# Four PSUM banks for the norm transposes, and a shorter routing sequence on the Vector engine

A Trainium2 kernel in raw Bass, reviewed for correctness before it was run.

## The reference

~~~python
import math
import jax, jax.numpy as jnp
from jax import lax
import numpy as np
D_MODEL = 1024
BATCH = 1
SEQ = 512
DEPTH = 2
CHUNK = 64
EPS = 1e-6
MASK_VALUE = -1e30
A_HEADS = 16
A_KV_HEADS = 2
A_GROUP = A_HEADS // A_KV_HEADS
A_HEAD_DIM = 64
A_WINDOW = 128
A_PREV_CHUNKS = A_WINDOW // CHUNK - 1
A_BAND = (A_PREV_CHUNKS + 1) * CHUNK
R_HEADS = 4
R_QK_DIM = 256
R_V_DIM = 256
R_ROPE_BASE = 10000.0
REL_BUCKETS = 32
REL_MAX_DIST = 128
N_GROUPS = 4
EXPERTS_PER_GROUP = 8
N_EXPERTS = N_GROUPS * EXPERTS_PER_GROUP
TOP_K = 2
D_EXPERT = 512
MOE_BLOCK = 128
IN_WIDTHS = (A_HEADS * A_HEAD_DIM, A_KV_HEADS * A_HEAD_DIM, A_KV_HEADS * A_HEAD_DIM,
             R_HEADS * R_QK_DIM, R_HEADS * R_QK_DIM, R_HEADS * R_V_DIM, R_HEADS * R_V_DIM,
             D_MODEL, D_MODEL)
IN_SPLITS = tuple(int(s) for s in np.cumsum(IN_WIDTHS)[:-1])
IN_TOTAL = int(sum(IN_WIDTHS))
kernel_name = "hybrid_swa_retention_hmoe_block"
def rms_norm(x, g):
    xf = x.astype(jnp.float32)
    y = xf * lax.rsqrt(jnp.mean(xf * xf, axis=-1, keepdims=True) + EPS)
    return (y * g.astype(jnp.float32)).astype(x.dtype)
def rel_bucket(rel):
    half = REL_BUCKETS // 2
    max_exact = half // 2
    offset = jnp.where(rel > 0, half, 0)
    n = jnp.abs(rel)
    nf = jnp.maximum(n, 1).astype(jnp.float32)
    large = max_exact + (jnp.log(nf / max_exact) / math.log(REL_MAX_DIST / max_exact)
                         * (half - max_exact)).astype(jnp.int32)
    large = jnp.minimum(large, half - 1)
    return offset + jnp.where(n < max_exact, n, large)
def rel_bias_band(table):
    n = jnp.arange(CHUNK)[:, None]
    m = jnp.arange(A_BAND)[None, :]
    buckets = rel_bucket(m - A_PREV_CHUNKS * CHUNK - n)
    return jnp.transpose(table[buckets], (2, 0, 1))
def band(xc):
    nc = xc.shape[1]
    xp = jnp.pad(xc, ((0, 0), (A_PREV_CHUNKS, 0), (0, 0), (0, 0), (0, 0)))
    return jnp.concatenate([xp[:, j:j + nc] for j in range(A_PREV_CHUNKS + 1)], axis=2)
def sliding_attention(q, k, v, q_gain, k_gain, sinks, bias):
    bsz, s = q.shape[0], q.shape[1]
    nc = s // CHUNK
    q = rms_norm(q, q_gain)
    k = rms_norm(k, k_gain)
    qc = q.reshape(bsz, nc, CHUNK, A_KV_HEADS, A_GROUP, A_HEAD_DIM)
    kb = band(k.reshape(bsz, nc, CHUNK, A_KV_HEADS, A_HEAD_DIM))
    vb = band(v.reshape(bsz, nc, CHUNK, A_KV_HEADS, A_HEAD_DIM))
    logits = jnp.einsum('bcqgrd,bckgd->bgrcqk', qc, kb,
                        preferred_element_type=jnp.float32) * (A_HEAD_DIM ** -0.5)
    logits = logits + bias.astype(jnp.float32).reshape(A_KV_HEADS, A_GROUP, CHUNK, A_BAND)[None, :, :, None]
    key_pos = jnp.arange(nc)[:, None] * CHUNK + jnp.arange(A_BAND)[None, :] - A_PREV_CHUNKS * CHUNK
    valid = (key_pos >= 0)[None, None, None, :, None, :]
    logits = jnp.where(valid, logits, MASK_VALUE)
    sink = sinks.astype(jnp.float32).reshape(A_KV_HEADS, A_GROUP)[None, :, :, None, None, None]
    mx = jnp.maximum(jnp.max(logits, axis=-1, keepdims=True), sink)
    p = jnp.exp(logits - mx)
    probs = p / (jnp.sum(p, axis=-1, keepdims=True) + jnp.exp(sink - mx))
    out = jnp.einsum('bgrcqk,bckgd->bcqgrd', probs.astype(v.dtype), vb)
    return out.reshape(bsz, s, A_HEADS * A_HEAD_DIM)
def rotary(x, pos):
    half = x.shape[-1] // 2
    inv = 1.0 / (R_ROPE_BASE ** jnp.linspace(0.0, 1.0, half, dtype=jnp.float32))
    ang = pos[:, None] * inv[None, :]
    cos = jnp.cos(ang)[None, :, None, :]
    sin = jnp.sin(ang)[None, :, None, :]
    x1, x2 = x[..., :half], x[..., half:]
    return jnp.concatenate([x1 * cos - x2 * sin, x1 * sin + x2 * cos], axis=-1)
def retention(q, k, v, g):
    bsz, s = q.shape[0], q.shape[1]
    nc = s // CHUNK
    dtype = v.dtype
    pos = jnp.arange(s, dtype=jnp.float32)
    q = rotary(q.astype(jnp.float32), pos)
    k = rotary(k.astype(jnp.float32), pos) * (R_QK_DIM ** -0.5)
    v = v.astype(jnp.float32)
    log_gamma = jnp.log(1.0 - 2.0 ** (-5.0 - jnp.arange(R_HEADS, dtype=jnp.float32)))
    n = jnp.arange(CHUNK, dtype=jnp.float32)
    inner_decay = jnp.exp(log_gamma[:, None, None] * jnp.abs(n[:, None] - n[None, :]))
    query_decay = jnp.exp(log_gamma[:, None] * (n + 1.0))
    key_decay = jnp.exp(log_gamma[:, None] * (CHUNK - 1.0 - n))
    chunk_decay = jnp.exp(log_gamma * CHUNK)
    def to_chunks(t):
        return jnp.transpose(t.reshape(bsz, nc, CHUNK, R_HEADS, t.shape[-1]), (1, 0, 3, 2, 4))
    def step(state, xs):
        qi, ki, vi = xs
        scores = jnp.einsum('bhnd,bhmd->bhnm', qi, ki) * inner_decay[None]
        out = (jnp.einsum('bhnm,bhme->bhne', scores, vi)
               + jnp.einsum('bhnd,bhde->bhne', qi, state) * query_decay[None, :, :, None])
        state = (state * chunk_decay[None, :, None, None]
                 + jnp.einsum('bhmd,bhme->bhde', ki * key_decay[None, :, :, None], vi))
        return state, out
    state0 = jnp.zeros((bsz, R_HEADS, R_QK_DIM, R_V_DIM), jnp.float32)
    _, oc = lax.scan(step, state0, (to_chunks(q), to_chunks(k), to_chunks(v)))
    o = jnp.transpose(oc, (1, 0, 3, 2, 4)).reshape(bsz, s, R_HEADS, R_V_DIM)
    o = o * lax.rsqrt(jnp.mean(o * o, axis=-1, keepdims=True) + EPS)
    o = o.reshape(bsz, s, R_HEADS * R_V_DIM) * jax.nn.silu(g.astype(jnp.float32))
    return o.astype(dtype)
def mixer_layer(x, norm_g, w_in, q_gain, k_gain, sinks, w_br_a, w_br_b, w_out, bias):
    bsz, s, _ = x.shape
    h = rms_norm(x, norm_g)
    proj = h @ w_in
    aq, ak, av, rq, rk, rv, rg, gate_a, gate_b = jnp.split(proj, IN_SPLITS, axis=-1)
    ya = sliding_attention(aq.reshape(bsz, s, A_HEADS, A_HEAD_DIM),
                           ak.reshape(bsz, s, A_KV_HEADS, A_HEAD_DIM),
                           av.reshape(bsz, s, A_KV_HEADS, A_HEAD_DIM),
                           q_gain, k_gain, sinks, bias) @ w_br_a
    yb = retention(rq.reshape(bsz, s, R_HEADS, R_QK_DIM),
                   rk.reshape(bsz, s, R_HEADS, R_QK_DIM),
                   rv.reshape(bsz, s, R_HEADS, R_V_DIM), rg) @ w_br_b
    merged = jax.nn.sigmoid(gate_a) * ya + jax.nn.sigmoid(gate_b) * yb
    return x + merged @ w_out
def hier_moe(x, norm_g, w_rg, w_re, w_gate, w_up, w_down):
    bsz, s, d = x.shape
    t = bsz * s
    h = rms_norm(x, norm_g).reshape(t, d)
    g_prob = jax.nn.softmax((h @ w_rg).astype(jnp.float32), axis=-1)
    g_idx = jnp.argmax(g_prob, axis=-1)
    g_w = jnp.max(g_prob, axis=-1, keepdims=True)
    e_logits = (h @ w_re).astype(jnp.float32).reshape(t, N_GROUPS, EXPERTS_PER_GROUP)
    e_logits = e_logits[jnp.arange(t), g_idx]
    e_w, e_idx = lax.top_k(jax.nn.softmax(e_logits, axis=-1), TOP_K)
    e_w = e_w / jnp.sum(e_w, axis=-1, keepdims=True)
    weights = g_w * e_w
    expert = g_idx[:, None] * EXPERTS_PER_GROUP + e_idx
    a = t * TOP_K
    flat_e = expert.reshape(a).astype(jnp.int32)
    flat_tok = jnp.arange(a, dtype=jnp.int32) // TOP_K
    flat_w = weights.reshape(a)
    order = jnp.argsort(flat_e)
    se = flat_e[order]
    counts = jnp.bincount(flat_e, length=N_EXPERTS)
    padded = ((counts + MOE_BLOCK - 1) // MOE_BLOCK) * MOE_BLOCK
    pend = jnp.cumsum(padded)
    pstart = pend - padded
    start = jnp.cumsum(counts) - counts
    dest = pstart[se] + jnp.arange(a, dtype=jnp.int32) - start[se]
    nb = (a + N_EXPERTS * (MOE_BLOCK - 1) + MOE_BLOCK - 1) // MOE_BLOCK
    buf = nb * MOE_BLOCK
    buf_tok = jnp.zeros((buf,), jnp.int32).at[dest].set(flat_tok[order])
    buf_w = jnp.zeros((buf,), jnp.float32).at[dest].set(flat_w[order])
    block_e = jnp.clip(jnp.searchsorted(pend, jnp.arange(nb) * MOE_BLOCK, side='right'), 0, N_EXPERTS - 1)
    xb = h[buf_tok].reshape(nb, MOE_BLOCK, d)
    def expert_block(args):
        xblk, e = args
        return (jax.nn.silu(xblk @ w_gate[e]) * (xblk @ w_up[e])) @ w_down[e]
    yb = lax.map(expert_block, (xb, block_e)).reshape(buf, d)
    y = jax.ops.segment_sum(yb.astype(jnp.float32) * buf_w[:, None], buf_tok, num_segments=t)
    return x + y.reshape(bsz, s, d).astype(x.dtype)
def setup_inputs(seed: int = 0) -> dict:
    key = jax.random.key(seed)
    ks = jax.random.split(key, 18)
    def nrm(k, shape, scale):
        return jax.random.normal(k, shape, jnp.float32) * scale
    a_w = A_HEADS * A_HEAD_DIM
    r_w = R_HEADS * R_V_DIM
    return {
        "x": nrm(ks[0], (BATCH, SEQ, D_MODEL), 1.0),
        "rel_bias": nrm(ks[1], (REL_BUCKETS, A_HEADS), 0.5),
        "mix_norm": 1.0 + nrm(ks[2], (DEPTH, D_MODEL), 0.02),
        "w_in": nrm(ks[3], (DEPTH, D_MODEL, IN_TOTAL), D_MODEL ** -0.5),
        "q_norm": 1.0 + nrm(ks[4], (DEPTH, A_HEAD_DIM), 0.02),
        "k_norm": 1.0 + nrm(ks[5], (DEPTH, A_HEAD_DIM), 0.02),
        "sinks": nrm(ks[6], (DEPTH, A_HEADS), 0.5),
        "w_branch_a": nrm(ks[7], (DEPTH, a_w, D_MODEL), a_w ** -0.5),
        "w_branch_b": nrm(ks[8], (DEPTH, r_w, D_MODEL), r_w ** -0.5),
        "w_out": nrm(ks[9], (DEPTH, D_MODEL, D_MODEL), D_MODEL ** -0.5),
        "ffn_norm": 1.0 + nrm(ks[10], (DEPTH, D_MODEL), 0.02),
        "w_router_group": nrm(ks[11], (DEPTH, D_MODEL, N_GROUPS), D_MODEL ** -0.5),
        "w_router_expert": nrm(ks[12], (DEPTH, D_MODEL, N_EXPERTS), D_MODEL ** -0.5),
        "w_gate": nrm(ks[13], (DEPTH, N_EXPERTS, D_MODEL, D_EXPERT), D_MODEL ** -0.5),
        "w_up": nrm(ks[14], (DEPTH, N_EXPERTS, D_MODEL, D_EXPERT), D_MODEL ** -0.5),
        "w_down": nrm(ks[15], (DEPTH, N_EXPERTS, D_EXPERT, D_MODEL), D_EXPERT ** -0.5),
    }
def reference(x, rel_bias, mix_norm, w_in, q_norm, k_norm, sinks, w_branch_a, w_branch_b,
              w_out, ffn_norm, w_router_group, w_router_expert, w_gate, w_up, w_down):
    bias = rel_bias_band(rel_bias)
    for l in range(DEPTH):
        x = mixer_layer(x, mix_norm[l], w_in[l], q_norm[l], k_norm[l], sinks[l],
                        w_branch_a[l], w_branch_b[l], w_out[l], bias)
        x = hier_moe(x, ffn_norm[l], w_router_group[l], w_router_expert[l],
                     w_gate[l], w_up[l], w_down[l])
    return x
_drawn_inputs = setup_inputs
def setup_inputs(seed=0):
    import zlib
    import numpy as np
    out = dict(_drawn_inputs(seed))
    spreads = {}
    factors = {'q_norm': 3.197, 'k_norm': 3.043, 'sinks': 37.024}
    for name, (base, spread) in spreads.items():
        noise = np.random.default_rng([zlib.crc32(name.encode()), seed]).standard_normal(out[name].shape)
        drawn = base * np.exp(spread * noise) if base else spread * noise
        out[name] = __import__('jax').numpy.asarray(drawn.astype(out[name].dtype))
    for name, factor in factors.items():
        out[name] = (out[name] * factor).astype(out[name].dtype)
    return out
~~~

## The kernel before

This version passed the check below.

Parts that the change does not touch are left out, as marked.

~~~python
from contextlib import ExitStack
import numpy as np
import concourse.bass as bass
from concourse import mybir
F32 = mybir.dt.float32
I32 = mybir.dt.int32
U32 = mybir.dt.uint32
F32R = mybir.dt.float32r
BF16 = mybir.dt.bfloat16
ALU = mybir.AluOpType
ACT = mybir.ActivationFunctionType
AX = mybir.AxisListType.X
P = 128
D = 1024
T = 512
DEPTH = 2
KD = D // P
NT = T // P
CHUNK = 64
BAND = 2 * CHUNK
HEADS, KV, HD = 16, 2, 64
RH, RD = 4, 256
BUCKETS = 32
NG, NE, F = 4, 32, 512
KF = F // P
BLK = 64
MAXBLK = NE + (2 * T - NE) // BLK + 1
EPS = 1e-6
BIG = 1e30
AQ, AK, AV, RQ, RK, RV, RG, GA, GB = 0, 1024, 1152, 1280, 2304, 3328, 4352, 5376, 6400
NREL = 192
CONSTS = [("ident", P), ("ones", P), ("upper", P), ("blk64", P), ("cos", T), ("sin", T),
          ("decay", RH * T), ("iota4", NT * NG), ("iota32", NE), ("group32", NE), ("iota64", BLK),
          ("upper64", NE)]
COFF = {}
# ... lines 36 to 39 left out
NCONST = _o
def shape_constants():
# ... lines 42 to 68 left out
    put("iota4", np.tile(np.arange(NG, dtype=np.float32) + 8, NT)[None, :].repeat(P, 0))
    put("iota32", np.arange(NE, dtype=np.float32)[None, :].repeat(P, 0))
    put("group32", (np.arange(NE) // (NE // NG)).astype(np.float32)[None, :].repeat(P, 0))
    put("iota64", np.arange(BLK, dtype=np.float32)[None, :].repeat(P, 0))
    j = np.arange(NE)
    put("upper64", (j[:, None] < j[None, :]).astype(np.float32) * BLK)
    return c, onehot
def tile_plan():
    plan = [("norm", i, None) for i in range(KD)]
    plan += [("ak", i, 0) for i in range(2)] + [("av", 2, 0)]
    plan += [("aq", 0, 1), ("vturn", 0, None), ("vturn", 1, None)] + [("aq", i, 1 + i // 4) for i in range(1, 8)]
    chunk = 3
    for g in range(2):
        for kind in ("rq", "rk", "rv", "rg"):
            plan += [(kind, 4 * g + i, chunk) for i in range(4)]
            chunk += 1
        plan += [("ga" if g == 0 else "bra", i, chunk + i // 4) for i in range(8)]
        chunk += 2
    for c in range(2):
        plan += [("gb", 4 * c + i, chunk) for i in range(4)]
        plan += [("brb", 4 * c + i, chunk + 1) for i in range(4)]
        chunk += 2
    plan += [("wo", i, chunk) for i in range(4)]
    for t in range(NT):
        plan += [("wo", 4 + t, chunk + 1)]
        if t >= 1:
            plan += [("norm2", 2 * (t - 1), None), ("norm2", 2 * (t - 1) + 1, None)]
    plan += [("norm2", 2 * (NT - 1), None), ("norm2", 2 * (NT - 1) + 1, None)]
    chunk += 2
    return plan, chunk
PLAN, NCH = tile_plan()
NTILE = len(PLAN)
assert NCH == 21
NB_PJ = 2
BANK_USES = [len(range(b, NTILE, NB_PJ)) for b in range(NB_PJ)]
QK_TILES = [n for n, (k, _, _) in enumerate(PLAN) if k in ("ak", "aq")]
MEAN_AT = {next(r for r in range(n + 1, NTILE) if PLAN[r][2] is not None): m
           for m, n in enumerate(QK_TILES)}
FIRST_R = max(MEAN_AT) + 1
UNITS = NT * HEADS // 2
RET_AT = {}
for _g, _k in enumerate(("ga", "bra")):
    _s = [n for n, (k, _, _) in enumerate(PLAN) if k == _k][0]
    for _i in range(8):
        RET_AT[_s + _i] = (2 * _g + _i // 4, _i % 4)
ST_OFF = [0, 512, 896, 1152]
RS_PARTS = [[0], [1], [2, 3]]
RV_CHUNKS = {c for k, _, c in PLAN if k == "rv"}
SPLIT = ("aq", "ak", "av", "rq", "rk", "rv", "rg", "ga", "gb")
def split_plan():
    tasks, last = [], [None] * 4
    for n, (kind, i, ch) in enumerate(PLAN):
        if kind not in SPLIT:
            continue
        if kind != "rv" or i % 4 == 0:
            for q in ([i % 4] if kind != "rv" else range(4)):
                at = n - 2 if last[q] is None else max(last[q], n - 2)
                end = at == n - 1 and last[q] == at and PLAN[at][0] == "rv"
                tasks.append((ch, q, n, at - end, end, last[q]))
        for q in ([i % 4] if kind != "rv" else range(4)):
            last[q] = n
    return tasks
TASKS = split_plan()
assert [t[3:5] for t in TASKS] == sorted(t[3:5] for t in TASKS)
SLOT_MIX = [10, 10, 0]
SLOT_USES = [s + NE // 2 for s in SLOT_MIX] + [NE // 2] * 3
def chunk_use(ch):
    return (ch + 1) // 2
DVE_LINKS = 294
CHUNK_END = [max(n for n, (_, _, c) in enumerate(PLAN) if c == i) + 1 for i in range(NCH)]
def mixer_chunk_source(i):
    cols = {1: AQ, 2: AQ + 512}
    order = {3: RQ, 4: RK, 5: RV, 6: RG, 7: GA, 8: GA + 512, 9: RQ + 512, 10: RK + 512, 11: RV + 512,
             12: RG + 512}
    cols.update(order)
    if i in cols:
        return "in", cols[i]
    return {13: ("bra", 0), 14: ("bra", 512), 15: ("in", GB), 16: ("brb", 0), 17: ("in", GB + 512),
            18: ("brb", 512), 19: ("out", 0), 20: ("out", 512)}[i]
def program(nc, x, rel_bias, mix_norm, w_in, q_norm, k_norm, sinks, w_branch_a, w_branch_b, w_out,
            ffn_norm, w_router_group, w_router_expert, w_gate, w_up, w_down, consts, onehot, out):
    ybuf = nc.dram_tensor("results_by_slot", (MAXBLK * BLK, D), F32, kind="Internal").ap()
    rel_dram = nc.dram_tensor("relative_bias", (HEADS, CHUNK, NREL), F32, kind="Internal").ap()
    ctx = ExitStack()
    with ctx:
        place = {}
        def sb(name, shape, dt=F32):
            place[name] = -(-nc.sbuf_base // 32) * 32
            return ctx.enter_context(nc.sbuf_tensor(name, shape, dt))
        def as_r(name, shape):
            return nc.alloc_sbuf_tensor_at(name + "_r", shape, F32R, offset=place[name])
        def sem(name):
            return ctx.enter_context(nc.semaphore(name))
        X = sb("X", [P, NT, D])
# ... lines 163 to 170 left out
        ST = sb("ST", [P, 1280])
# ... lines 172 to 179 left out
        S = sb("S", [P, 2, 2, BAND])
        PT = sb("PT", [P, 2, 2, BAND])
# ... lines 182 to 184 left out
        AA = sb("AA", [P, NT, NE], BF16)
# ... lines 186 to 189 left out
        bank = [ctx.enter_context(nc.psum_tensor(f"bank{i}", [P, 512], F32)) for i in range(8)]
# ... lines 191 to 194 left out
        def gathered(t, k):
            rows = (merged, hT)[t // 2][:, 4 * (t % 2) + 2 * k:4 * (t % 2) + 2 * k + 2, :]
            return rows.rearrange("p a t -> p (a t)")
        merged2 = rkv.rearrange("p (k t) -> p k t", t=T)
        X_r, hT_r, ring_r = as_r("X", [P, NT, D]), as_r("hT", [P, KD, T]), as_r("ring", [P, 3, 4096])
# ... lines 200 to 208 left out
        def split_part(c, q):
            w, w_r, hi = slots[c % 2], ring_r[:, c % 2, :], high_parts[q]
            if c in RV_CHUNKS:
                return w[:, 1024 * q:1024 * (q + 1)], w_r[:, 1024 * q:1024 * (q + 1)], hi
            w, w_r = (v.rearrange("p (k n) -> p k n", k=KD)[:, :, q * P:(q + 1) * P] for v in (w, w_r))
            return w, w_r, hi.rearrange("p (k n) -> p k n", k=KD)
        slot4 = [s.rearrange("p (k n) -> p k n", k=KF) for s in slots]
        sgb = rg
        gains = rg[:, :, :].rearrange("p (a b) t -> p a (b t)", a=2)
        xrow, yrow = hT[:, 0, :], hT[:, 1, :]
        xTe = hT[:, 2, :].rearrange("q (j h r) -> q j h r", j=4, h=2)
        act_s, act_g = hT[:, 3, 0:256], hT[:, 3, 256:512]
        act_T = hT[:, 4, 0:256].rearrange("q (j h r) -> q j h r", j=2, h=2)
        sel = PT[:, 0, :, :].rearrange("p a b -> p (a b)").rearrange("p (t s) -> p t s", t=NT)
        seq = [ST[:, 256 * k:256 * (k + 1)].rearrange("p (t s) -> p t s", t=NT) for k in range(2)]
        gate_up = [ring[:, 0:2, :], mix[:, 0:2, :]]
        ss, rstd, qg, kg, eps, sinkB = (small[:, 0:4], small[:, 4:8], small[:, 8:9], small[:, 9:10],
                                        small[:, 10:11], small[:, 12:28])
        mx, nm, es, rs, rden = (small[:, 32 + 4 * i:36 + 4 * i] for i in range(5))
        w12 = small[:, 56:64].rearrange("p (k t) -> p k t", k=2)
        gmax, gsum, gw, gidx, m1, m2, i1, i2, p2, dn = (small[:, 64 + 4 * i:68 + 4 * i] for i in range(10))
        destf = small[:, 104:112].rearrange("p (k t) -> p k t", k=2)
        ahead = small[:, 112:120].rearrange("p (k t) -> p k t", k=2)
        Lg = ST[:, 0:144].rearrange("p (t e) -> p t e", t=NT)
        gd = ST[:, 144:160].rearrange("p (t e) -> p t e", t=NT)
        gx = ST[:, 160:176].rearrange("p (t e) -> p t e", t=NT)
        me, tmp, A1, A2, base = (ST[:, 176 + 128 * i:304 + 128 * i].rearrange("p (t e) -> p t e", t=NT)
                                 for i in range(5))
        cntT = ST[0:NE, 944:1072]
        nbT = ST[0:NE, 1072:1200]
        const_in = sem("const_in")
        const2_in = sem("const2_in")
        x_in = [sem(f"x_in{t}") for t in range(NT)]
        x_kept = sem("x_kept")
# ... lines 243 to 257 left out
        full = sem("full")
        free = [sem(f"free{b}") for b in range(NB_PJ)]
        x_ready = sem("x_ready")
        ss_done = sem("ss_done")
# ... lines 262 to 319 left out
        def _(sp):
# ... lines 321 to 333 left out
            with sp.Fori(0, DEPTH) as l:
                sp.dma_start(gains[:, 0, :], mix_norm[bass.ds(l, 1), :].to_broadcast([P, D])).then_inc(gain_in, 16)
                for h in range(2):
                    sp.dma_start(qg[h * HD:(h + 1) * HD, :], q_norm[bass.ds(l, 1), :].rearrange("a d -> d a"))\
                        .then_inc(gain_in, 16)
                    sp.dma_start(kg[h * HD:(h + 1) * HD, :], k_norm[bass.ds(l, 1), :].rearrange("a d -> d a"))\
                        .then_inc(gain_in, 16)
                sp.dma_start(sinkB, sinks[bass.ds(l, 1), :].to_broadcast([P, HEADS])).then_inc(gain_in, 16)
                sp.wait_ge(u_full, sp.snap(before_last) + 1)
                for i in range(NCH):
                    s = i % 2
                    if i >= 2:
                        sp.wait_ge(full, l * NTILE + CHUNK_END[i - 2])
                    if i == NCH - 2:
                        sp.sem_inc(passed_sp, 1)
# ... lines 349 to 366 left out
                for e, w, ch in ((1, 0, NCH - 3), (1, 1, NCH - 3), (0, 1, NCH - 2), (0, 0, NCH - 1), (1, 2, NCH - 1)):
                    sp.wait_ge(full, l * NTILE + CHUNK_END[ch])
                    expert_weights(l, e, e, w)
                sp.wait_ge(routed, l + 1)
# ... lines 371 to 387 left out
        def _(pl):
# ... lines 389 to 394 left out
            pl.wait_ge(setup_vec, 1)
            pl.dma_start(rel_dram, small_rel(ST)[:, None, :].to_broadcast([HEADS, CHUNK, NREL])).then_inc(rel_out, 16)
            pl.wait_ge(w_arr[1], 16)
            pl.dma_start(cst[:, P:], consts[:, P:]).then_inc(const2_in, 16)
# ... lines 399 to 404 left out
            for i in range(MAXBLK * BLK // P):
                pl.dma_start(ybuf[i * P:(i + 1) * P, :], zero).then_inc(y_out if i == 0 else zero_out, 16)
            cnt = pl.alloc_register("pl_blocks")
            pl.reg_mov(cnt, 0)
            glob = pl.alloc_register("pl_row")
            with pl.Fori(0, DEPTH) as l:
# ... lines 411 to 414 left out
                for n, (kind, i, _) in enumerate(PLAN):
                    if kind in ("rq", "rk"):
                        n_raw += 1
                    if kind in ("rq", "rk") and i % 2 == 1:
# ... lines 419 to 421 left out
                        if pairs == 0:
                            pl.wait_ge(zero_out, 16 * (MAXBLK * BLK // P - 1))
                            pl.wait_ge(y_out, 16)
                        W(rraw, 16, n_raw)
                        pl.tensor_tensor(rot[:, 0, :], b, C("sin"), ALU.mult).then_inc(link_p, 1)
                        pl.tensor_tensor(rot[:, 1, :], a, C("sin"), ALU.mult).then_inc(link_p, 1)
                        W(link_p, 48, 6 * pairs + 2)
                        pl.tensor_tensor(a, a, C("cos"), ALU.mult).then_inc(link_p, 1)
                        pl.tensor_tensor(b, b, C("cos"), ALU.mult).then_inc(link_p, 1)
                        W(link_p, 48, 6 * pairs + 4)
                        pl.tensor_tensor(a, a, rot[:, 0, :], ALU.subtract).then_inc(link_p, 1)
                        pl.tensor_tensor(b, b, rot[:, 1, :], ALU.add).then_inc(link_p, 1)
                        W(link_p, 48, 6 * pairs + 6)
                        pairs += 1
# ... lines 436 to 439 left out
                pl.dma_start(wr[:, :, NG:NG + NE], w_router_expert[bass.ds(l, 1)].rearrange(
                    "a (k q) n -> q (a k) n", q=P)).then_inc(gain2_in, 16)
                pl.dma_start(gains[:, 1, :], ffn_norm[bass.ds(l, 1), :].to_broadcast([P, D])).then_inc(gain2_in, 16)
                pl.wait_ge(zero_out, 16 * (MAXBLK * BLK // P - 1))
                W(routed, 1, 1)
                pl.sem_inc(passed_pl, 1)
# ... lines 446 to 476 left out
        def _(pe):
# ... lines 478 to 486 left out
            with pe.Fori(0, DEPTH) as l:
# ... lines 488 to 490 left out
                outs = [0]
                def head_mean(count, get):
                    if norms[0] > 0:
                        W(n_root, 14, norms[0])
# ... lines 495 to 501 left out
                def logits(u):
# ... lines 503 to 516 left out
                    ins.then_inc(lg_full, 1)
                def turn(u):
                    W(pr_done, UNITS, u + 1)
                    if u >= 1:
# ... lines 521 to 566 left out
                def ret_step(h, k):
# ... lines 568 to 572 left out
                    elif k == 2:
                        ret_out(h, 0)
                        ret_out(h, 1)
                    else:
                        W(rsq, 8, 2 * h + 2)
                        head_mean(2, [(C("ones"), sq[:, e, :]) for e in range(2)])
                def router_logits(t):
                    W(hT_a, 12, 8 + t + 1)
                    W(hT_v, 12, 8 + t + 1)
                    if t == 0:
                        W(gain2_in, 48, 48)
                    for k in range(KD):
                        ins = pe.matmul(bank[4][:, t * 36:(t + 1) * 36], hT[:, k, t * P:(t + 1) * P], wr[:, k, :],
                                        start=(k == 0), stop=(k == KD - 1))
                    return ins
                bank_n = [0] * NB_PJ
                for n, (kind, i, ch) in enumerate(PLAN):
                    b = n % NB_PJ
                    ps = bank[b]
                    if kind == "norm2" and i % 2 == 0:
                        for t in {NT - 2: [0], NT - 1: list(range(1, NT - 1))}.get(i // 2, []):
                            router_logits(t)
                    W(free[b], BANK_USES[b], bank_n[b] + 1)
                    bank_n[b] += 1
                    if kind in ("norm", "norm2"):
                        t, half = i // 2, i % 2
                        W(hn_done, 2 * NT, NT * (kind == "norm2") + t + 1)
                        for k in range(4):
                            ins = pe.transpose(ps[:, k * P:(k + 1) * P], hn[:, t, (4 * half + k) * P:
                                                                            (4 * half + k + 1) * P], C("ident"))
# ... lines 603 to 612 left out
                    if kind in SPLIT and kind != "rv":
                        W(lo_done, len(TASKS), max(j for j, task in enumerate(TASKS) if task[2] <= n) + 1)
                    elif kind not in SPLIT and PLAN[n - 1][2] != ch:
                        W(w_arr[s], 16 * SLOT_USES[s], 16 * chunk_use(ch))
                    if kind == "ak" and i == 0:
                        W(hT_v, 12, 8)
                    src = None
                    if kind in ("bra", "brb"):
                        src = qTv if kind == "bra" else rqv
                        if kind == "bra":
                            W(at_done, UNITS, UNITS)
# ... lines 624 to 739 left out
        def _(ac):
            ac.dma_start(small[0:BUCKETS, 128:128 + HEADS], rel_bias).then_inc(const_in, 16)
            ac.dma_start(PT[0:BUCKETS, 0:1, :, :].rearrange("p a b c -> p (a b c)")[:, 0:NREL], onehot)\
                .then_inc(const_in, 16)
# ... lines 744 to 750 left out
            with ac.Fori(0, DEPTH) as l:
# ... lines 752 to 760 left out
                def root():
                    W(n_full, 14, roots[0] + 1)
                    if roots[0] > 0:
                        if roots[0] <= 10:
                            W(qk_done, 10, roots[0])
                        else:
                            W(ret_done, 8, 2 * (roots[0] - 10))
                    ac.activation(rr[:, :], bank[3][:, :], ACT.Sqrt, bias=eps, scale=1.0 if roots[0] < 10 else 1.0 / RD).then_inc(n_root, 1)
                    roots[0] += 1
                def split_high(n, end):
                    for j, (c, q, _, at, at_end, last) in enumerate(TASKS):
                        if (at, at_end) != (n, end):
                            continue
                        if c == 0:
                            W(kv_arr, 80, 80)
                        else:
                            W(w_arr[c % 2], 16 * SLOT_USES[c % 2], 16 * chunk_use(c))
                        if last is not None and PLAN[last][0] == "rv" and q < 3:
                            W(rv_read, 6, 3 * (PLAN[last][1] // 4) + q + 1)
                        elif last is not None:
                            W(full, NTILE, last + 1)
                        w, _, hi = split_part(c, q)
                        ac.activation(hi, w, ACT.Copy).then_inc(hi_done, 1)
                for t in range(NT):
                    W(x_ready, NT, t + 1)
                    squares(0, t)
                for n, (kind, i, ch) in enumerate(PLAN):
                    b = n % NB_PJ
                    ps = bank[b]
                    if kind == "wo" and i >= 4:
                        W(x_done, 8, i + 1)
                        squares(1, i - 4)
                    if kind == "norm":
                        W(full, NTILE, n + 1)
                        k0, t = 4 * (i % 2), i // 2
                        ac.activation(hT_r[:, k0:k0 + 4, t * P:(t + 1) * P],
                                      ps[:, :].rearrange("p (k t) -> p k t", t=P), ACT.Copy).then_inc(hT_a, 1)
                    if kind == "norm2" and i % 2 == 1:
                        W(full, NTILE, n + 1)
                        ac.activation(hT[:, 4:8, (i // 2) * P:(i // 2 + 1) * P],
                                      ps[:, :].rearrange("p (k t) -> p k t", t=P), ACT.Copy).then_inc(hT_a, 1)
                        W(hT_a, 12, 8 + i // 2 + 1)
                        ac.sem_inc(free[b], 1)
                    if kind in ("aq", "ak"):
                        W(full, NTILE, n + 1)
                        dst = qTv[:, i, :] if kind == "aq" else kT[:, i, CHUNK:CHUNK + T]
                        m = QK_TILES.index(n)
                        ac.activation(dst, ps[:, :], ACT.Copy)
# ... lines 809 to 813 left out
                    if kind == "av":
                        W(full, NTILE, n + 1)
                        ac.wait_ge(rel_out, 16)
                        ac.activation(v_T[:, CHUNK:], ps[:, :], ACT.Copy).then_inc(vT_done, 1)
                        W(vT_done, 2, 2)
                        ac.sem_inc(free[b], 1)
                    if kind in ("rq", "rk"):
                        W(full, NTILE, n + 1)
                        dst = rqv[:, i, :] if kind == "rq" else rk[:, i % 4, :]
                        m = [q for q in range(NTILE) if PLAN[q][0] in ("rq", "rk")].index(n)
                        ac.activation(dst, ps[:, :], ACT.Copy).then_inc(rraw, 1)
                        W(rraw, 16, m + 1)
# ... lines 826 to 892 left out
                W(rt_act, 4, 1)
                ac.activation(gx, gd, ACT.Exp).then_inc(rt_act, 1)
                W(rt_act, 4, 3)
                ac.activation(p2, dn, ACT.Exp).then_inc(rt_act, 1)
                W(routed, 1, 1)
                def take_rows():
# ... lines 899 to 915 left out
        def _(dv):
# ... lines 917 to 928 left out
            with dv.Fori(0, DEPTH) as l:
# ... lines 930 to 932 left out
                def link(ins):
                    n_link[0] += 1
                    ins.then_inc(link_v, 1)
                    dv.wait_ge(link_v, l * DVE_LINKS + n_link[0])
                def normalise(which, t):
                    W(sd_done, 2 * NT, NT * which + t + 1)
                    link(dv.reciprocal(rstd[:, t:t + 1], rstd[:, t:t + 1]))
                    if t == 0:
                        if which == 0:
                            W(gain_in, 96, 96)
                        else:
                            W(gain2_in, 48, 48)
                    dv.scalar_tensor_tensor(out=hn[:, t, :], in0=X[:, t, :], scalar=rstd[:, t:t + 1],
                                            in1=gains[:, which, :], op0=ALU.mult, op1=ALU.mult)\
                        .then_inc(hn_done, 1)
                    if which == 0 and t == 0:
                        link(dv.tensor_scalar(qg, qg, HD ** -0.5, None, ALU.mult))
                def evacuated(b, ins):
                    link(ins)
                    dv.sem_inc(free[b], 1)
                def qk_norm(m):
                    W(n_root, 14, m + 1)
                    link(dv.reciprocal(rr[:, :], rr[:, :]))
                    dst = kT[:, m, CHUNK:CHUNK + T] if m < 2 else qTv[:, m - 2, :]
                    dv.scalar_tensor_tensor(out=dst, in0=dst, scalar=kg if m < 2 else qg, in1=rr[:, :],
                                            op0=ALU.mult, op1=ALU.mult).then_inc(qk_done, 1)
                def split_low(n, end):
                    for j, (c, q, _, at, at_end, _) in enumerate(TASKS):
                        if (at, at_end) == (n, end):
                            W(hi_done, len(TASKS), j + 1)
                            w, w_r, hi = split_part(c, q)
                            dv.tensor_tensor(w_r, w, hi.bitcast(F32), ALU.subtract).then_inc(lo_done, 1)
                for n, (kind, i, ch) in enumerate(PLAN):
                    b = n % NB_PJ
                    ps = bank[b]
                    if kind == "norm2" and i % 2 == 0:
                        normalise(1, i // 2)
                    if kind == "norm" and i == 0:
                        normalise(0, 0)
                    if kind == "norm" and i % 2 == 0 and i // 2 + 1 < NT:
                        normalise(0, i // 2 + 1)
                    if kind == "norm":
                        k0, t = 4 * (i % 2), i // 2
                        if i % 2 == 0:
                            W(saved, NT, t + 1)
                        W(ss_done, 2 * NT, t + 1)
# ... lines 979 to 982 left out
                        dv.sem_inc(free[b], 1)
                    if kind == "norm2" and i % 2 == 0:
                        W(full, NTILE, n + 1)
                        dv.tensor_copy(hT[:, 0:4, (i // 2) * P:(i // 2 + 1) * P],
                                       ps[:, :].rearrange("p (k t) -> p k t", t=P)).then_inc(hT_v, 1)
# ... lines 988 to 997 left out
                    if kind == "bra":
                        W(full, NTILE, n + 1)
                        W(sga_done, 8, 8)
                        dv.tensor_tensor(merged[:, i, :], merged[:, i, :], ps[:, :], ALU.mult).then_inc(mg_done, 1)
                        W(mg_done, 16, i + 1)
                        dv.sem_inc(free[b], 1)
# ... lines 1004 to 1023 left out
                    if 0 <= u < UNITS:
# ... lines 1025 to 1042 left out
                        link(dv.tensor_tensor(mx[:, c2], mx[:, c2], sk, ALU.max))
                        link(dv.tensor_scalar(nm[:, c2], mx[:, c2], -1.0, None, ALU.mult))
                        dv.tensor_tensor(es[:, c2], sk, nm[:, c2], ALU.add).then_inc(mx_done, 1)
                        split_low(n, False)
                        W(ex_done, UNITS, u + 1)
                        link(dv.tensor_tensor(rden[:, c2], rs[:, c2], es[:, c2], ALU.add))
                        link(dv.reciprocal(rden[:, c2], rden[:, c2]))
                        for hh in range(2):
                            ins = dv.tensor_scalar(Su[:, hh, :], Su[:, hh, :], rden[:, 2 * q + hh:2 * q + hh + 1],
                                                   None, ALU.mult)
                        ins.then_inc(pr_done, 1)
                    else:
                        split_low(n, False)
                    split_low(n, True)
                    if n in RET_AT:
                        h, k = RET_AT[n]
                        o = COFF["decay"][0] + T * h
                        for part in {0: [0], 1: [1, 2]}.get(k, []):
                            W(rs_full, 12, 3 * h + part + 1)
                            if part == 0 and h > 0:
                                W(ro_full, 8, 2 * h)
                            for n_, mt in enumerate(RS_PARTS[part]):
                                w = T - P * mt
                                off = 0 if n_ == 0 else T - P * RS_PARTS[part][0]
                                ins = dv.tensor_tensor(ST[:, ST_OFF[mt]:ST_OFF[mt] + w],
                                                       bank[6 + part % 2][:, off:off + w], cst[:, o:o + w], ALU.mult)
                            ins.then_inc(st_done, 1)
                        if k == 3:
                            W(n_root, 14, 11 + h)
                            link(dv.reciprocal(rr[:, :], rr[:, :]))
                            W(rg_done, 8, 4 * (h // 2) + 4)
                            for e in range(2):
                                link(dv.tensor_tensor(rqv[:, 2 * h + e, :], bank[7 - e][:, :], rr[:, :], ALU.mult))
                                dv.tensor_tensor(rqv[:, 2 * h + e, :], rqv[:, 2 * h + e, :],
                                                 rg[:, 2 * (h % 2) + e, :], ALU.mult).then_inc(ret_done, 1)
                def bc(a, w):
                    return a[:, :, None].to_broadcast([P, NT, w])
                def first_best(dst_idx, vals, best, big, iota, w):
                    link(dv.tensor_tensor(tmp[:, :, 0:w], vals, bc(best, w), ALU.is_ge))
                    link(dv.scalar_tensor_tensor(out=tmp[:, :, 0:w], in0=tmp[:, :, 0:w], scalar=-big, in1=iota,
                                                 op0=ALU.mult, op1=ALU.add))
                    link(dv.tensor_reduce(dst_idx, tmp[:, :, 0:w], AX, ALU.min))
                i4 = C("iota4").rearrange("p (t e) -> p t e", t=NT)
                i32 = C("iota32")[:, None, :].to_broadcast([P, NT, NE])
                g32 = C("group32")[:, None, :].to_broadcast([P, NT, NE])
                W(rt_full, 3, 1)
                link(dv.tensor_copy(Lg, bank[4][:, 0:144].rearrange("p (t e) -> p t e", t=NT)))
                link(dv.tensor_reduce(gmax, Lg[:, :, 0:NG], AX, ALU.max))
                link(dv.tensor_tensor(gd, Lg[:, :, 0:NG], bc(gmax, NG), ALU.subtract))
                dv.sem_inc(rt_act, 1)
                first_best(gidx, Lg[:, :, 0:NG], gmax, 8.0, i4, NG)
                link(dv.tensor_scalar(gidx, gidx, 0.0, None, ALU.add))
                link(dv.tensor_tensor(tmp, g32, bc(gidx, NE), ALU.is_equal))
                link(dv.tensor_scalar(tmp, tmp, BIG, -BIG, ALU.mult, ALU.add))
                link(dv.tensor_tensor(me, Lg[:, :, NG:NG + NE], tmp, ALU.add))
                for k, (m, idx, A) in enumerate(((m1, i1, A1), (m2, i2, A2))):
                    link(dv.tensor_reduce(m, me, AX, ALU.max))
                    first_best(idx, me, m, 64.0, i32, NE)
                    link(dv.tensor_scalar(idx, idx, 64.0, None, ALU.add))
                    link(dv.tensor_tensor(A, i32, bc(idx, NE), ALU.is_equal))
                    if k == 0:
                        link(dv.scalar_tensor_tensor(out=me, in0=A, scalar=-2 * BIG, in1=me, op0=ALU.mult, op1=ALU.add))
                dv.tensor_tensor(AA[:, :, :], A1, A2, ALU.add).then_inc(rt_vec, 1)
                link(dv.tensor_tensor(dn, m2, m1, ALU.subtract))
                W(rt_act, 4, 2)
                dv.sem_inc(rt_act, 1)
                W(rt_full, 3, 2)
                link(dv.tensor_copy(cntT, bank[6][0:NE, 0:P]))
                link(dv.tensor_scalar(nbT, cntT, float(BLK), 1.0, ALU.is_gt, ALU.add))
                for k in range(2, T // BLK):
                    link(dv.scalar_tensor_tensor(out=nbT, in0=cntT, scalar=float(k * BLK), in1=nbT,
                                                 op0=ALU.is_gt, op1=ALU.add))
                dv.sem_inc(rt_vec, 1)
                link(dv.tensor_reduce(gsum, gx, AX, ALU.add))
                link(dv.reciprocal(gw, gsum))
                W(rt_act, 4, 4)
                link(dv.tensor_scalar(dn, p2, 1.0, None, ALU.add))
                link(dv.reciprocal(dn, dn))
                link(dv.tensor_tensor(w12[:, 0, :], gw, dn, ALU.mult))
                link(dv.tensor_tensor(w12[:, 1, :], w12[:, 0, :], p2, ALU.mult))
                W(rt_full, 3, 3)
                link(dv.tensor_copy(nblk[:, :], bank[3][0:1, 0:NE]))
                link(dv.tensor_copy(me[:, 0, :], bank[7][:, 0:NE]))
                link(dv.tensor_tensor(base, bank[5][:, 0:P].rearrange("p (t e) -> p t e", t=NT),
                                      me[:, 0:1, :].to_broadcast([P, NT, NE]), ALU.add))
                for k, A in enumerate((A1, A2)):
                    link(dv.tensor_tensor(tmp, A, base, ALU.mult))
                    link(dv.tensor_reduce(destf[:, k, :], tmp, AX, ALU.add))
                link(dv.tensor_copy(dest[:, :, :], destf))
                link(dv.tensor_copy(ahead, destf))
                dv.sem_inc(rt_vec, 1)
                dv.sem_inc(routed, 1)
                def select(q):
                    n = q + l
                    dv.wait_ge(row_full, q + 1)
                    for k in range(2):
                        dv.tensor_tensor(seq[k], C("iota64")[:, None, :].to_broadcast([P, NT, BLK]),
                                         ahead[:, k, :][:, :, None].to_broadcast([P, NT, BLK]), ALU.is_equal)\
                            .then_inc(sel_link, 1)
                    dv.wait_ge(sel_link, n * 3 + 2)
                    dv.tensor_tensor(sel, seq[0], seq[1], ALU.add).then_inc(sel_done, 1)
                    dv.tensor_scalar(ahead, ahead, -float(BLK), None, ALU.add).then_inc(sel_link, 1)
                    dv.wait_ge(sel_link, n * 3 + 3)
                    dv.sem_inc(passed_dv, 1)
                def take_turned():
                    q = dv.snap(prep)
                    dv.wait_ge(xt_full, q + 1)
                    dv.tensor_copy(hT[:, 2, :], bank[1][:, :]).then_inc(xt_done, 1)
                    dv.reg_add(prep, prep, 1)
                    select(dv.snap(prep))
                select(dv.snap(prep))
                take_turned()
                with dv.Fori(0, NE) as e:
                    nb = dv.value_load(nblk[0:1, bass.ds(e, 1)], min_val=1, max_val=8)
                    with dv.Fori(0, nb):
                        c = dv.snap(cnt)
                        dv.wait_ge(sg_done, c + 1)
                        dv.tensor_tensor(act_g, act_s, bank[2][:, 256:512], ALU.mult).then_inc(ac_done, 1)
                        dv.wait_ge(at_full, c + 1)
                        dv.tensor_copy(hT[:, 4, 0:256], bank[3][:, 0:256]).then_inc(aT_done, 1)
                        take_turned()
                        dv.reg_add(cnt, cnt, 1)
                for t in range(NT):
                    W(y_in[t], 32, 32)
                    for k in range(2):
                        dv.scalar_tensor_tensor(out=X[:, t, :], in0=gathered(t, k), scalar=w12[:, k, t:t + 1], in1=X[:, t, :],
                                                op0=ALU.mult, op1=ALU.add).then_inc(cmb, 1)
                        W(cmb, 2 * NT, 2 * t + k + 1)
                    dv.sem_inc(x_ready, 1)
                assert n_link[0] == DVE_LINKS, n_link[0]
def small_rel(ST):
    return ST[0:HEADS, 0:NREL]
_INS = ["x", "rel_bias", "mix_norm", "w_in", "q_norm", "k_norm", "sinks", "w_branch_a", "w_branch_b", "w_out",
        "ffn_norm", "w_router_group", "w_router_expert", "w_gate", "w_up", "w_down"]
def kernel(**inputs):
# ... lines 1178 to 1181 left out
    for name in _INS:
        a = np.ascontiguousarray(inputs[name])
        arrays[f"in_{name}"] = a
        args.append(nc.dram_tensor(f"in_{name}", a.shape, mybir.dt.from_np(a.dtype), kind="ExternalInput").ap())
    arrays["in_consts"], arrays["in_onehot"] = shape_constants()
    args.append(nc.dram_tensor("in_consts", (P, NCONST), F32, kind="ExternalInput").ap())
    args.append(nc.dram_tensor("in_onehot", (BUCKETS, NREL), F32, kind="ExternalInput").ap())
    args.append(nc.dram_tensor("out_x", (1, T, D), F32, kind="ExternalOutput").ap())
# ... lines 1190 to 1193 left out
~~~

## The change

The transposes of the two norms get more PSUM room. The first norm rotates over banks 0 to 3 and the second uses banks 2 and 3, while the projections keep alternating between 0 and 1. The Vector engine's routing chain is shortened by reusing the biased index array as the one-hot comparison, counting blocks on one column and reducing slot numbers straight into `ahead`. The final mixing weights are computed after the first row selection, so that they stay off the path to the first expert block.

~~~diff
--- before.py
+++ after.py
@@ -98,10 +98,17 @@
     return plan, chunk
 PLAN, NCH = tile_plan()
 NTILE = len(PLAN)
 assert NCH == 21
-NB_PJ = 2
-BANK_USES = [len(range(b, NTILE, NB_PJ)) for b in range(NB_PJ)]
+NB_PJ = 4
+def bank_plan():
+    banks, turn = [], 0
+    for kind, i, _ in PLAN:
+        banks.append({"norm": i % 4, "norm2": 2 + i % 2}.get(kind, turn))
+        turn ^= not kind.startswith("norm")
+    return banks
+BANK_OF = bank_plan()
+BANK_USES = [BANK_OF.count(b) for b in range(NB_PJ)]
 QK_TILES = [n for n, (k, _, _) in enumerate(PLAN) if k in ("ak", "aq")]
 MEAN_AT = {next(r for r in range(n + 1, NTILE) if PLAN[r][2] is not None): m
            for m, n in enumerate(QK_TILES)}
 FIRST_R = max(MEAN_AT) + 1
@@ -133,9 +140,9 @@
 SLOT_MIX = [10, 10, 0]
 SLOT_USES = [s + NE // 2 for s in SLOT_MIX] + [NE // 2] * 3
 def chunk_use(ch):
     return (ch + 1) // 2
-DVE_LINKS = 294
+DVE_LINKS = 289
 CHUNK_END = [max(n for n, (_, _, c) in enumerate(PLAN) if c == i) + 1 for i in range(NCH)]
 def mixer_chunk_source(i):
     cols = {1: AQ, 2: AQ + 512}
     order = {3: RQ, 4: RK, 5: RV, 6: RG, 7: GA, 8: GA + 512, 9: RQ + 512, 10: RK + 512, 11: RV + 512,
@@ -226,9 +233,9 @@
                                         small[:, 10:11], small[:, 12:28])
         mx, nm, es, rs, rden = (small[:, 32 + 4 * i:36 + 4 * i] for i in range(5))
         w12 = small[:, 56:64].rearrange("p (k t) -> p k t", k=2)
         gmax, gsum, gw, gidx, m1, m2, i1, i2, p2, dn = (small[:, 64 + 4 * i:68 + 4 * i] for i in range(10))
-        destf = small[:, 104:112].rearrange("p (k t) -> p k t", k=2)
+        nb_col = small[0:NE, 104:105]
         ahead = small[:, 112:120].rearrange("p (k t) -> p k t", k=2)
         Lg = ST[:, 0:144].rearrange("p (t e) -> p t e", t=NT)
         gd = ST[:, 144:160].rearrange("p (t e) -> p t e", t=NT)
         gx = ST[:, 160:176].rearrange("p (t e) -> p t e", t=NT)
@@ -586,9 +593,9 @@
                                         start=(k == 0), stop=(k == KD - 1))
                     return ins
                 bank_n = [0] * NB_PJ
                 for n, (kind, i, ch) in enumerate(PLAN):
-                    b = n % NB_PJ
+                    b = BANK_OF[n]
                     ps = bank[b]
                     if kind == "norm2" and i % 2 == 0:
                         for t in {NT - 2: [0], NT - 1: list(range(1, NT - 1))}.get(i // 2, []):
                             router_logits(t)
@@ -784,9 +791,9 @@
                 for t in range(NT):
                     W(x_ready, NT, t + 1)
                     squares(0, t)
                 for n, (kind, i, ch) in enumerate(PLAN):
-                    b = n % NB_PJ
+                    b = BANK_OF[n]
                     ps = bank[b]
                     if kind == "wo" and i >= 4:
                         W(x_done, 8, i + 1)
                         squares(1, i - 4)
@@ -962,9 +969,9 @@
                             W(hi_done, len(TASKS), j + 1)
                             w, w_r, hi = split_part(c, q)
                             dv.tensor_tensor(w_r, w, hi.bitcast(F32), ALU.subtract).then_inc(lo_done, 1)
                 for n, (kind, i, ch) in enumerate(PLAN):
-                    b = n % NB_PJ
+                    b = BANK_OF[n]
                     ps = bank[b]
                     if kind == "norm2" and i % 2 == 0:
                         normalise(1, i // 2)
                     if kind == "norm" and i == 0:
@@ -1076,13 +1083,13 @@
                                 dv.tensor_tensor(rqv[:, 2 * h + e, :], rqv[:, 2 * h + e, :],
                                                  rg[:, 2 * (h % 2) + e, :], ALU.mult).then_inc(ret_done, 1)
                 def bc(a, w):
                     return a[:, :, None].to_broadcast([P, NT, w])
-                def first_best(dst_idx, vals, best, big, iota, w):
+                def first_best(best_idx, vals, best, big, iota, w):
                     link(dv.tensor_tensor(tmp[:, :, 0:w], vals, bc(best, w), ALU.is_ge))
                     link(dv.scalar_tensor_tensor(out=tmp[:, :, 0:w], in0=tmp[:, :, 0:w], scalar=-big, in1=iota,
                                                  op0=ALU.mult, op1=ALU.add))
-                    link(dv.tensor_reduce(dst_idx, tmp[:, :, 0:w], AX, ALU.min))
+                    link(dv.tensor_reduce(best_idx, tmp[:, :, 0:w], AX, ALU.min))
                 i4 = C("iota4").rearrange("p (t e) -> p t e", t=NT)
                 i32 = C("iota32")[:, None, :].to_broadcast([P, NT, NE])
                 g32 = C("group32")[:, None, :].to_broadcast([P, NT, NE])
                 W(rt_full, 3, 1)
@@ -1090,47 +1097,42 @@
                 link(dv.tensor_reduce(gmax, Lg[:, :, 0:NG], AX, ALU.max))
                 link(dv.tensor_tensor(gd, Lg[:, :, 0:NG], bc(gmax, NG), ALU.subtract))
                 dv.sem_inc(rt_act, 1)
                 first_best(gidx, Lg[:, :, 0:NG], gmax, 8.0, i4, NG)
-                link(dv.tensor_scalar(gidx, gidx, 0.0, None, ALU.add))
-                link(dv.tensor_tensor(tmp, g32, bc(gidx, NE), ALU.is_equal))
-                link(dv.tensor_scalar(tmp, tmp, BIG, -BIG, ALU.mult, ALU.add))
-                link(dv.tensor_tensor(me, Lg[:, :, NG:NG + NE], tmp, ALU.add))
+                link(dv.tensor_tensor(tmp, g32, bc(gidx, NE), ALU.not_equal))
+                link(dv.scalar_tensor_tensor(out=me, in0=tmp, scalar=-BIG, in1=Lg[:, :, NG:NG + NE],
+                                             op0=ALU.mult, op1=ALU.add))
                 for k, (m, idx, A) in enumerate(((m1, i1, A1), (m2, i2, A2))):
                     link(dv.tensor_reduce(m, me, AX, ALU.max))
                     first_best(idx, me, m, 64.0, i32, NE)
-                    link(dv.tensor_scalar(idx, idx, 64.0, None, ALU.add))
-                    link(dv.tensor_tensor(A, i32, bc(idx, NE), ALU.is_equal))
+                    link(dv.tensor_tensor(A, tmp, bc(idx, NE), ALU.is_equal))
                     if k == 0:
                         link(dv.scalar_tensor_tensor(out=me, in0=A, scalar=-2 * BIG, in1=me, op0=ALU.mult, op1=ALU.add))
                 dv.tensor_tensor(AA[:, :, :], A1, A2, ALU.add).then_inc(rt_vec, 1)
                 link(dv.tensor_tensor(dn, m2, m1, ALU.subtract))
                 W(rt_act, 4, 2)
                 dv.sem_inc(rt_act, 1)
+                link(dv.tensor_reduce(gsum, gx, AX, ALU.add))
+                link(dv.reciprocal(gw, gsum))
                 W(rt_full, 3, 2)
                 link(dv.tensor_copy(cntT, bank[6][0:NE, 0:P]))
-                link(dv.tensor_scalar(nbT, cntT, float(BLK), 1.0, ALU.is_gt, ALU.add))
+                link(dv.tensor_scalar(nb_col, cntT[:, 0:1], float(BLK), 1.0, ALU.is_gt, ALU.add))
                 for k in range(2, T // BLK):
-                    link(dv.scalar_tensor_tensor(out=nbT, in0=cntT, scalar=float(k * BLK), in1=nbT,
+                    last = k == T // BLK - 1
+                    link(dv.scalar_tensor_tensor(out=nbT if last else nb_col, in0=cntT if last else cntT[:, 0:1],
+                                                 scalar=float(k * BLK),
+                                                 in1=nb_col.to_broadcast([NE, P]) if last else nb_col,
                                                  op0=ALU.is_gt, op1=ALU.add))
                 dv.sem_inc(rt_vec, 1)
-                link(dv.tensor_reduce(gsum, gx, AX, ALU.add))
-                link(dv.reciprocal(gw, gsum))
-                W(rt_act, 4, 4)
-                link(dv.tensor_scalar(dn, p2, 1.0, None, ALU.add))
-                link(dv.reciprocal(dn, dn))
-                link(dv.tensor_tensor(w12[:, 0, :], gw, dn, ALU.mult))
-                link(dv.tensor_tensor(w12[:, 1, :], w12[:, 0, :], p2, ALU.mult))
                 W(rt_full, 3, 3)
                 link(dv.tensor_copy(nblk[:, :], bank[3][0:1, 0:NE]))
                 link(dv.tensor_copy(me[:, 0, :], bank[7][:, 0:NE]))
                 link(dv.tensor_tensor(base, bank[5][:, 0:P].rearrange("p (t e) -> p t e", t=NT),
                                       me[:, 0:1, :].to_broadcast([P, NT, NE]), ALU.add))
                 for k, A in enumerate((A1, A2)):
                     link(dv.tensor_tensor(tmp, A, base, ALU.mult))
-                    link(dv.tensor_reduce(destf[:, k, :], tmp, AX, ALU.add))
-                link(dv.tensor_copy(dest[:, :, :], destf))
-                link(dv.tensor_copy(ahead, destf))
+                    link(dv.tensor_reduce(ahead[:, k, :], tmp, AX, ALU.add))
+                link(dv.tensor_copy(dest[:, :, :], ahead))
                 dv.sem_inc(rt_vec, 1)
                 dv.sem_inc(routed, 1)
                 def select(q):
                     n = q + l
@@ -1150,8 +1152,13 @@
                     dv.tensor_copy(hT[:, 2, :], bank[1][:, :]).then_inc(xt_done, 1)
                     dv.reg_add(prep, prep, 1)
                     select(dv.snap(prep))
                 select(dv.snap(prep))
+                W(rt_act, 4, 4)
+                link(dv.tensor_scalar(dn, p2, 1.0, None, ALU.add))
+                link(dv.reciprocal(dn, dn))
+                link(dv.tensor_tensor(w12[:, 0, :], gw, dn, ALU.mult))
+                link(dv.tensor_tensor(w12[:, 1, :], w12[:, 0, :], p2, ALU.mult))
                 take_turned()
                 with dv.Fori(0, NE) as e:
                     nb = dv.value_load(nblk[0:1, bass.ds(e, 1)], min_val=1, max_val=8)
                     with dv.Fori(0, nb):
~~~

## The check

The check is the build for the chip, then a run in the instruction-level simulator with its race detector on. The run must end, and the outputs must be finite and agree with the reference within bounds. The ways it can end:

A. it passes
B. a data race: two accesses to the same memory (SBUF, PSUM or DRAM) that nothing orders, a PSUM bank conflict among them
C. a semaphore race: a wait that different increments can meet, or an increment or clear that is not ordered with a wait and can change what the wait sees
D. deadlock or hang: instructions wait on each other for ever, whether the build finds the cycle, the simulator stops, or the run times out
E. NaN or inf turns up in an output or on the way
F. wrong values: finite, but they differ from the reference by more than the check allows
G. a read of memory that was never written or still holds another tile's data, or an access out of bounds
H. the build refuses the kernel: no space, an operand or instruction that the hardware rules do not allow, or a check of the builder such as low-precision accumulation
I. the chip stops the program with an error

## The review, before the run

**Banks 2 and 3, new tenants (least trusted).** `BANK_OF` moves only the norm tiles. Eight norm tiles precede the first projection and norm2 tiles come in pairs, so every other tile keeps its old bank 0 or 1.
- First norm, then attention and head means. Bank 3 is next written by the mean at tile 9. Attention units start at `FIRST_R` = 22. PE has already passed `W(hT_v, 12, 8)` at the first `ak` tile. That covers all eight Vector evacuations. The Scalar copy of each tile should be covered too, because the Vector low part needs the high part that Scalar writes; those lines are not shown.
- Last head mean, then norm2 in bank 3. DVE waits `W(n_root, 14, 11 + h)` for h = 3 before any norm2 `hn_done`, and PE waits on `hn_done` before the transpose.
- Attention, then norm2 in bank 2. `W(at_done, UNITS, UNITS)` at `bra` comes long before.
- norm2, then `nblk` in bank 3 and gate/up in bank 2. The last `router_logits` waits for `hT_a` and `hT_v` at 12, so both evacuations are over.
- Experts, then the next layer's norm. DVE's reads of `bank[2]` and `bank[3]` precede its next `hn_done` in program order. Scalar's share of bank 2 reaches DVE through `sg_done`.

**`free` counts.** Each tile should give one increment to `free[b]`: DVE for norm and even norm2, Scalar for odd norm2. `BANK_USES` counts the same list, so `l * uses + k + 1` holds in both layers. Bank use k+1 starts only after use k is freed, so increments from two engines cannot overtake each other. The first wait needs one initial increment per bank. That loop is not shown; if it named only two banks, PE would stop at tile 2. The semaphore list is sized by `NB_PJ`, so a general loop is likely.

**Link count.** Two links go in the group mask, two in the `idx` adjustments and one in the `ahead` copy. 294 − 5 = 289. The block-count chain still has seven links, and the moved reductions and weights keep theirs.

**Routing values.**
- `tmp` after `first_best` holds iota, or iota − 64 at maxima. All its values are distinct, so `tmp == min` marks exactly the first maximum, as before.
- `gidx` is already 0 to 3, because iota4 is offset by 8 and `big` is 8. Adding 0.0 did nothing.
- `not_equal * -BIG + Lg` equals the old mask.
- `cntT` should hold each expert's count replicated over its columns: `bank[7]` gives the same expert offsets to every token from `nbT`. Counting on column 0 and broadcasting in the last step therefore gives the same `nbT`. `nb_col` sits in the old `destf` columns and starts at partition 0, like `cntT`.
- `ahead` has the layout of `destf`, and `dest` is copied from it before the first `select` decrements it.

**Overwrites in `ST`.** `seq` covers columns 0 to 511, which include `gx` at 160. `gsum` now runs after `W(rt_act, 4, 2)` and before `select`, so `gx` is still intact. The postponed weights read only `p2`, `dn`, `gw` and the `w12` they have just written, all in `small`. `dn` is rewritten only after `W(rt_act, 4, 4)`, when Scalar has read it. `w12` is used by the final combine, later on the same engine.

**Deadlock.** The fourth `rt_act` increment, Scalar's second, does not depend on `routed`, so postponing the wait closes no cycle. PE's tile order is unchanged.

**Build.** Stride-0 `in1` operands were already used in `scalar_tensor_tensor`. `not_equal` is the one new ALU name.

A 87%, B 4%, C 1%, D 4%, E 0%, F 2%, G 1%, H 1%, I 0%

Forecast: A

## The result

The version passed the check.

## An earlier try

An earlier version of this change produced NaN or inf:

~~~text
NonfiniteError: small has 512 nonfinite elements, 100%
~~~

From that version to this one:

~~~diff
--- before.py
+++ after.py
@@ -1105,18 +1105,20 @@
                     link(dv.tensor_reduce(m, me, AX, ALU.max))
                     first_best(idx, me, m, 64.0, i32, NE)
                     link(dv.tensor_tensor(A, tmp, bc(idx, NE), ALU.is_equal))
                     if k == 0:
                         link(dv.scalar_tensor_tensor(out=me, in0=A, scalar=-2 * BIG, in1=me, op0=ALU.mult, op1=ALU.add))
                 dv.tensor_tensor(AA[:, :, :], A1, A2, ALU.add).then_inc(rt_vec, 1)
                 link(dv.tensor_tensor(dn, m2, m1, ALU.subtract))
                 W(rt_act, 4, 2)
                 dv.sem_inc(rt_act, 1)
+                link(dv.tensor_reduce(gsum, gx, AX, ALU.add))
+                link(dv.reciprocal(gw, gsum))
                 W(rt_full, 3, 2)
                 link(dv.tensor_copy(cntT, bank[6][0:NE, 0:P]))
                 link(dv.tensor_scalar(nb_col, cntT[:, 0:1], float(BLK), 1.0, ALU.is_gt, ALU.add))
                 for k in range(2, T // BLK):
                     last = k == T // BLK - 1
                     link(dv.scalar_tensor_tensor(out=nbT if last else nb_col, in0=cntT if last else cntT[:, 0:1],
                                                  scalar=float(k * BLK),
                                                  in1=nb_col.to_broadcast([NE, P]) if last else nb_col,
                                                  op0=ALU.is_gt, op1=ALU.add))
@@ -1145,20 +1147,18 @@
                     dv.wait_ge(sel_link, n * 3 + 3)
                     dv.sem_inc(passed_dv, 1)
                 def take_turned():
                     q = dv.snap(prep)
                     dv.wait_ge(xt_full, q + 1)
                     dv.tensor_copy(hT[:, 2, :], bank[1][:, :]).then_inc(xt_done, 1)
                     dv.reg_add(prep, prep, 1)
                     select(dv.snap(prep))
                 select(dv.snap(prep))
-                link(dv.tensor_reduce(gsum, gx, AX, ALU.add))
-                link(dv.reciprocal(gw, gsum))
                 W(rt_act, 4, 4)
                 link(dv.tensor_scalar(dn, p2, 1.0, None, ALU.add))
                 link(dv.reciprocal(dn, dn))
                 link(dv.tensor_tensor(w12[:, 0, :], gw, dn, ALU.mult))
                 link(dv.tensor_tensor(w12[:, 1, :], w12[:, 0, :], p2, ALU.mult))
                 take_turned()
                 with dv.Fori(0, NE) as e:
                     nb = dv.value_load(nblk[0:1, bass.ds(e, 1)], min_val=1, max_val=8)
                     with dv.Fori(0, nb):
~~~

## Which parts matter

Each of these was run through the same check:

- the change without its part at lines 788 to 966 (from `b = n % NB_PJ`) of the kernel before: deadlocked ("DeadlockException: Deadlock detected! / simulate(): machine quiescent with 9 timeline(s) still parked — deadlock: /   core 0 I-4319: parked on SemWait { wait: SyncWait { sync_type: semaphore, id: 127, ant_name: Some("full"), wait_mode: sem_ge_reg, wait_value: None, wait_reg: Some("Activation_tmp_4316") }, receive_overhead_ns: 8 }")

## Why

**Mixing weights and `ST`.** The earlier try decides this place. `select` writes its one-hot rows into `seq`, and `seq[0]` is `ST[:, 0:256]`. The exponentials lie inside it: `gx = ST[:, 160:176]`. As `(t s)` with 64 columns per `t`, those are t = 2, s = 32 to 47.

The earlier try ran `link(dv.tensor_reduce(gsum, gx, AX, ALU.add))` after the first `select`. Each `gsum` then added four comparison results instead of four exponentials. A nonzero one needs a first choice in token tile 2 whose slot is 32 to 47. 1024 assignments over 32 experts average 32 each, so tile 2 normally stays below that range. Zero sums make `reciprocal(gw, gsum)` infinite. `gw` lies in `small` and has 128 × 4 = 512 elements, which matches "small has 512 nonfinite elements, 100%". The tool does not name the instruction; `gw` is the first such write in code order.

The passing version differs only in moving the sum and reciprocal to just after `W(rt_act, 4, 2)`. The count of two means that Scalar has written `gx`, and every `select` of that layer comes later on the same engine. The deferred rest reads `dn`, `p2`, `gw` and the `w12` it has just written, all in `small` outside the columns that `select` writes. `W(rt_act, 4, 4)` covers `p2`. The fourth increment of `rt_act`, which is Scalar's second, precedes Scalar's own `W(routed, 1, 1)`, so the later wait closes no cycle.

**One bank map for three engines.** The run with Scalar's and Vector's `b = n % NB_PJ` put back, with `NB_PJ` at 4, deadlocked. The two maps agree for the eight norm tiles and for tiles 8 and 9. Tile 10, `av`, has `BANK_OF` 0, but 10 % 4 is 2. Scalar would copy from bank 2 and run `ac.sem_inc(free[b], 1)` on `free[2]`.

In plan order that increment comes first, and PE's wait at tile 12 (`vturn`) comes after it. Tile 12 is the fifth use of bank 0, after tiles 0, 4, 8 and 10, so PE asks `free[0]` for 5. With one starting increment, which is not shown, only 4 arrive. Scalar has already passed `av` and goes on to a later wait on `full`, which PE cannot satisfy. The message shows Scalar parked on `full`; PE's tile comes from this count. In the passing version all three loops use `BANK_OF[n]`, and `BANK_USES` counts the same list.

**Sharing banks 2 and 3.** Before the second norm reuses bank 3, Vector waits `W(n_root, 14, 11 + h)` and PE waits on `hn_done`. For bank 2, `W(at_done, UNITS, UNITS)` comes long before. `W(hT_v, 12, 8)` closes Vector's reads of the first norm. The race detector reported nothing.

**Routing numbers.** After `first_best`, `tmp` holds distinct values, so `is_equal` against its minimum marks one expert, as the old index comparison did. `ahead` feeds `dest` before `select` lowers it. The shortened block count needs every column of `cntT` to be equal; the producing matmul is left out, and the passing run supports it. `DVE_LINKS` falls by the five removed links, 294 to 289, and the assert holds.

**Not settled.** Keeping the old routing arithmetic, or reverting only Scalar's or only Vector's bank line, was not run. No time is shown for either version.

## On a chip

The Trainium skill's page "PSUM — Partial Sum Buffer" says that two engines on one bank and quadrant at once raise an error and spoil data, so the new sharing of banks 2 and 3 rests on the semaphores holding under real timing. The simulator run supports that, but no chip run and no speed gain is shown.

## The review in hindsight

The forecast was right. The step that decided it is "`gsum` now runs after `W(rt_act, 4, 2)` and before `select`, so `gx` is still intact", reached by setting `seq`'s columns 0 to 511 against `gx` at 160. That placement is the whole difference from the earlier try that gave nonfinite values.

The paragraph on `free` counts also named the right invariant, one increment to `free[b]` per tile, with `BANK_USES` counted from the same list. The deadlocked run shows what happens when the consumers use another map.

The review gave its least trust to the new tenants of banks 2 and 3. It closed them by the lines shown and stated which parts were hidden. The shown failures came from the `ST` overlay, which it checked, and from bank-map agreement, which it touched through the `free` counts without comparing the three loops by name; no conclusion of it is shown to be wrong.

## What to carry to other kernels

When work is moved past another step to shorten a path, list the columns that step and the engines running beside it write and compare them with every input of the moved work, overlaid views included. Move only the part whose inputs survive: here the sum had to stay ahead of the selection, while the rest could follow it. When a rotation of buffers changes, make every engine take the buffer index from the same table, because an increment on the wrong buffer's semaphore can starve the producer.
